# A change to a kernel

A Trainium2 kernel in Tile. Each change is traced through the code before it is run; then its result is given, and at the end why.

## The reference

~~~python
import math
import jax, jax.numpy as jnp
from jax import lax
import numpy as np
D_MODEL = 1024
BATCH = 1
SEQ = 1024
DEPTH = 1
CHUNK = 64
N_MIXERS = 2
EXPAND = 2
D_INNER = EXPAND * D_MODEL
SC_WIDTH = 3
SSD_HEAD_DIM = 64
SSD_HEADS = D_INNER // SSD_HEAD_DIM
SSD_GROUPS = 8
SSD_HPG = SSD_HEADS // SSD_GROUPS
SSD_STATE = 128
SSD_CONV = 4
SSD_XBC = D_INNER + 2 * SSD_GROUPS * SSD_STATE
SSD_IN = D_INNER + SSD_XBC + SSD_HEADS
N_SC_LAYERS = (DEPTH + N_MIXERS - 1) // N_MIXERS
N_SSD_LAYERS = DEPTH // N_MIXERS
EPS = 1e-6
kernel_name = "hybrid_shortconv_ssd_sandwich"
def rms_norm(x, g):
    xf = x.astype(jnp.float32)
    y = xf * lax.rsqrt(jnp.mean(xf * xf, axis=-1, keepdims=True) + EPS)
    return (y * g.astype(jnp.float32)).astype(x.dtype)
def causal_dwconv(u, w):
    width, ch = w.shape
    return lax.conv_general_dilated(
        u, w[:, None, :].astype(u.dtype), window_strides=(1,),
        padding=[(width - 1, 0)], dimension_numbers=("NWC", "WIO", "NWC"),
        feature_group_count=ch)
def short_conv_mixer(u, w_in, conv_w, w_out):
    z, bg, cg, v = jnp.split(u @ w_in.astype(u.dtype), 4, axis=-1)
    y = bg * causal_dwconv(cg * v, conv_w) * jax.nn.silu(z)
    return y @ w_out.astype(u.dtype)
def ssd_chunked(x, dt, a, bm, cm):
    bsz, seqlen = x.shape[0], x.shape[1]
    nc = seqlen // CHUNK
    x = x.astype(jnp.float32).reshape(bsz, nc, CHUNK, SSD_GROUPS, SSD_HPG, SSD_HEAD_DIM)
    dt = dt.reshape(bsz, nc, CHUNK, SSD_GROUPS, SSD_HPG)
    a = a.reshape(SSD_GROUPS, SSD_HPG)
    bm = bm.astype(jnp.float32).reshape(bsz, nc, CHUNK, SSD_GROUPS, SSD_STATE)
    cm = cm.astype(jnp.float32).reshape(bsz, nc, CHUNK, SSD_GROUPS, SSD_STATE)
    a_cum = jnp.cumsum(dt * a, axis=2)
    xdt = x * dt[..., None]
    ac = jnp.moveaxis(a_cum, 2, -1)
    seg = ac[..., :, None] - ac[..., None, :]
    mask = jnp.tril(jnp.ones((CHUNK, CHUNK), dtype=bool))
    decay = jnp.exp(jnp.where(mask, seg, -jnp.inf))
    cb = jnp.einsum("bclgn,bcsgn->bcgls", cm, bm)
    y_diag = jnp.einsum("bcgkls,bcsgkp->bclgkp", cb[:, :, :, None] * decay, xdt)
    decay_states = jnp.exp(a_cum[:, :, -1:] - a_cum)
    states = jnp.einsum("bclgn,bclgk,bclgkp->bcgkpn", bm, decay_states, xdt)
    chunk_decay = jnp.exp(a_cum[:, :, -1])
    def step(h, inp):
        s, d = inp
        return h * d[..., None, None] + s, h
    h0 = jnp.zeros((bsz, SSD_GROUPS, SSD_HPG, SSD_HEAD_DIM, SSD_STATE), jnp.float32)
    _, h_prev = lax.scan(step, h0, (jnp.moveaxis(states, 1, 0), jnp.moveaxis(chunk_decay, 1, 0)))
    h_prev = jnp.moveaxis(h_prev, 0, 1)
    y_off = jnp.einsum("bclgn,bcgkpn,bclgk->bclgkp", cm, h_prev, jnp.exp(a_cum))
    return (y_diag + y_off).reshape(bsz, seqlen, SSD_HEADS, SSD_HEAD_DIM)
def ssd_mixer(u, w_in, conv_w, conv_b, dt_bias, a_log, d_skip, norm_w, w_out):
    bsz, seqlen, _ = u.shape
    proj = u @ w_in.astype(u.dtype)
    z = proj[..., :D_INNER]
    xbc = proj[..., D_INNER:D_INNER + SSD_XBC]
    dt_raw = proj[..., D_INNER + SSD_XBC:]
    xbc = jax.nn.silu(causal_dwconv(xbc, conv_w) + conv_b.astype(u.dtype))
    gn = SSD_GROUPS * SSD_STATE
    xs = xbc[..., :D_INNER]
    bm = xbc[..., D_INNER:D_INNER + gn]
    cm = xbc[..., D_INNER + gn:]
    dt = jax.nn.softplus(dt_raw.astype(jnp.float32) + dt_bias.astype(jnp.float32))
    a = -jnp.exp(a_log.astype(jnp.float32))
    y = ssd_chunked(xs, dt, a, bm, cm)
    y = y + d_skip.astype(jnp.float32)[:, None] * xs.astype(jnp.float32).reshape(
        bsz, seqlen, SSD_HEADS, SSD_HEAD_DIM)
    yg = (y.reshape(bsz, seqlen, D_INNER) * jax.nn.silu(z.astype(jnp.float32)))
    yg = yg.reshape(bsz, seqlen, SSD_GROUPS, D_INNER // SSD_GROUPS)
    yg = yg * lax.rsqrt(jnp.mean(yg * yg, axis=-1, keepdims=True) + EPS)
    yg = yg.reshape(bsz, seqlen, D_INNER) * norm_w.astype(jnp.float32)
    return yg.astype(u.dtype) @ w_out.astype(u.dtype)
def setup_inputs(seed: int = 0) -> dict:
    key = jax.random.key(seed)
    ks = jax.random.split(key, 16)
    f32 = jnp.float32
    x = jax.random.normal(ks[0], (BATCH, SEQ, D_MODEL), f32)
    pre_norm = 1.0 + 0.02 * jax.random.normal(ks[1], (DEPTH, D_MODEL), f32)
    post_norm = 1.0 + 0.02 * jax.random.normal(ks[2], (DEPTH, D_MODEL), f32)
    sc_w_in = jax.random.normal(ks[3], (N_SC_LAYERS, D_MODEL, 4 * D_INNER), f32) * D_MODEL ** -0.5
    sc_conv_w = jax.random.normal(ks[4], (N_SC_LAYERS, SC_WIDTH, D_INNER), f32) * SC_WIDTH ** -0.5
    sc_w_out = jax.random.normal(ks[5], (N_SC_LAYERS, D_INNER, D_MODEL), f32) * D_INNER ** -0.5
    ssd_w_in = jax.random.normal(ks[6], (N_SSD_LAYERS, D_MODEL, SSD_IN), f32) * D_MODEL ** -0.5
    ssd_conv_w = jax.random.normal(ks[7], (N_SSD_LAYERS, SSD_CONV, SSD_XBC), f32) * SSD_CONV ** -0.5
    ssd_conv_b = 0.01 * jax.random.normal(ks[8], (N_SSD_LAYERS, SSD_XBC), f32)
    dt0 = jnp.exp(jax.random.uniform(ks[9], (N_SSD_LAYERS, SSD_HEADS), f32,
                                     math.log(1e-3), math.log(1e-1)))
    ssd_dt_bias = dt0 + jnp.log(-jnp.expm1(-dt0))
    ssd_a_log = jnp.log(jax.random.uniform(ks[10], (N_SSD_LAYERS, SSD_HEADS), f32, 1.0, 16.0))
    ssd_d_skip = 1.0 + 0.1 * jax.random.normal(ks[11], (N_SSD_LAYERS, SSD_HEADS), f32)
    ssd_norm = 1.0 + 0.02 * jax.random.normal(ks[12], (N_SSD_LAYERS, D_INNER), f32)
    ssd_w_out = jax.random.normal(ks[13], (N_SSD_LAYERS, D_INNER, D_MODEL), f32) * D_INNER ** -0.5
    return {"x": x, "pre_norm": pre_norm, "post_norm": post_norm,
            "sc_w_in": sc_w_in, "sc_conv_w": sc_conv_w, "sc_w_out": sc_w_out,
            "ssd_w_in": ssd_w_in, "ssd_conv_w": ssd_conv_w, "ssd_conv_b": ssd_conv_b,
            "ssd_dt_bias": ssd_dt_bias, "ssd_a_log": ssd_a_log, "ssd_d_skip": ssd_d_skip,
            "ssd_norm": ssd_norm, "ssd_w_out": ssd_w_out}
def reference(x, pre_norm, post_norm, sc_w_in, sc_conv_w, sc_w_out, ssd_w_in, ssd_conv_w,
              ssd_conv_b, ssd_dt_bias, ssd_a_log, ssd_d_skip, ssd_norm, ssd_w_out):
    h = x
    for i in range(DEPTH):
        u = rms_norm(h, pre_norm[i])
        j = i // N_MIXERS
        if i % N_MIXERS == 0:
            m = short_conv_mixer(u, sc_w_in[j], sc_conv_w[j], sc_w_out[j])
        else:
            m = ssd_mixer(u, ssd_w_in[j], ssd_conv_w[j], ssd_conv_b[j], ssd_dt_bias[j],
                          ssd_a_log[j], ssd_d_skip[j], ssd_norm[j], ssd_w_out[j])
        h = h + rms_norm(m, post_norm[i])
    return h
_drawn_inputs = setup_inputs
def setup_inputs(seed=0):
    import zlib
    import numpy as np
    out = dict(_drawn_inputs(seed))
    spreads = {}
    factors = {}
    for name, (base, spread) in spreads.items():
        noise = np.random.default_rng([zlib.crc32(name.encode()), seed]).standard_normal(out[name].shape)
        drawn = base * np.exp(spread * noise) if base else spread * noise
        out[name] = __import__('jax').numpy.asarray(drawn.astype(out[name].dtype))
    for name, factor in factors.items():
        out[name] = (out[name] * factor).astype(out[name].dtype)
    return out
~~~

## The kernel

This version passes the check below.

~~~python
from contextlib import ExitStack
import concourse.bass as bass
import concourse.tile as tile
from concourse import mybir
from concourse.masks import make_identity
from concourse._compat import with_exitstack
F32 = mybir.dt.float32
F32R = mybir.dt.float32r
BF16 = mybir.dt.bfloat16
AF = mybir.ActivationFunctionType
ALU = mybir.AluOpType
EPS = 1e-6
WARM = 14
@with_exitstack
def kernel_body(
    ctx: ExitStack,
    tc: tile.TileContext,
    x: bass.AP,
    pre_norm: bass.AP,
    post_norm: bass.AP,
    w_in: bass.AP,
    conv_w: bass.AP,
    w_out: bass.AP,
    out: bass.AP,
):
    nc = tc.nc
    P = 128
    _, L, D = x.shape
    CI = w_out.shape[1]
    NT = L // P
    NK = D // P
    NC = CI // P
    HB = 512
    NE = D // HB
    TAPS = conv_w.shape[1]
    KH = NK // 2
    TH = NT // 2
    Z, BG, CG, V = 0, 1, 2, 3
    assert L == 2 * HB and D == 2 * HB and NK == NT == 8
    xf = x.rearrange("b l d -> (b l) d")
    of = out.rearrange("b l d -> (b l) d")
    wiv = w_in[0].rearrange("(k p) n -> p k n", p=P)
    wov = w_out[0].rearrange("(c p) n -> p c n", p=P)
    const = ctx.enter_context(tc.tile_pool(name="const", bufs=1))
    small = ctx.enter_context(tc.tile_pool(name="small", bufs=2))
    up = ctx.enter_context(tc.tile_pool(name="up", bufs=7))
    wp = ctx.enter_context(tc.tile_pool(name="wp", bufs=3))
    raw = ctx.enter_context(tc.tile_pool(name="raw", bufs=3))
    psum = ctx.enter_context(tc.tile_pool(name="psum", bufs=8, space=bass.MemoryType.PSUM))
    dram = ctx.enter_context(tc.tile_pool(name="dram", bufs=1, space=bass.MemoryType.DRAM))
    ctx.enter_context(tc.manual_schedule())
    def bank(name):
        return psum.tile([P, HB], F32, tag="bank", name=name)
    def flat(t):
        return t.rearrange("p a b -> p (a b)")
    ident = const.tile([P, P], F32, tag="ident", name="ident")
    eps_t = const.tile([P, 1], F32, tag="eps_t", name="eps_t")
    cw = const.tile([P, TAPS * NC], F32, tag="cw", name="cw")
    CH = NC // 2
    SK = {"c": 0, "e": 1, "f": 2, "d": 3}
    TK = {"d": 0, "e": 1, "g": 2, "c": 3}
    y_d = dram.tile([P, NC, L], F32, tag="y_d", name="y_d")
    s_d = dram.tile([P, 4, CH, HB], F32, tag="s_d", name="s_d")
    t_d = dram.tile([P, 4, CH, HB], F32, tag="t_d", name="t_d")
    def rstd_start(ss, name, n=1):
        sd = small.tile([P, n], F32, tag=f"sd{n}", name=f"sd_{name}")
        nc.scalar.activation(sd, ss, AF.Sqrt, bias=eps_t)
        return sd, ss, name, n
    def rstd_finish(started):
        sd, ss, name, n = started
        def col(tag):
            return small.tile([P, n], F32, tag=f"{tag}{n}", name=f"{tag}_{name}")
        ve, r0, r2, nt, hr, rs = (col(tag) for tag in ("ve", "r0", "r2", "nt", "hr", "rs"))
        nc.vector.tensor_scalar(ve, ss, EPS, None, op0=ALU.add)
        nc.vector.reciprocal(r0, sd)
        nc.vector.tensor_mul(r2, r0, r0)
        nc.vector.tensor_scalar(hr, r0, -0.5, None, op0=ALU.mult)
        nc.vector.tensor_mul(nt, r2, ve)
        nc.vector.scalar_tensor_tensor(rs, nt, 3.0, hr, op0=ALU.subtract, op1=ALU.mult)
        return rs
    PAIRS = [(c, tys) for c in range(NC) for tys in ((CG, V), (Z, BG))]
    raws, sums, wt = {}, {}, {}
    def fetch(p, rows=(0, 1)):
        if p >= len(PAIRS):
            return
        c, tys = PAIRS[p]
        if p not in raws:
            raws[p] = raw.tile([P, 2, NK, P], F32, tag="raw", name=f"raw_{p}")
        for n in rows:
            c0 = tys[n] * CI + c * P
            nc.sync.dma_start(raws[p][:, n], wiv[:, :, c0 : c0 + P])
    def add_s(p, part):
        if p >= len(PAIRS):
            return
        r = raws[p]
        a11, a12, a21, a22 = (flat(r[:, n, k * KH : (k + 1) * KH]) for n in (0, 1) for k in (0, 1))
        if part == 0:
            sums[p] = raw.tile([P, 4, HB], F32, tag="sum", name=f"sum_{p}", bufs=1)
        s = sums[p]
        if part == 0:
            nc.gpsimd.tensor_add(s[:, 1], a21, a22)
            nc.gpsimd.tensor_sub(s[:, 0], s[:, 1], a11)
        else:
            nc.gpsimd.tensor_sub(s[:, 2], a11, a21)
            nc.gpsimd.tensor_sub(s[:, 3], a12, s[:, 0])
    def split(src, hi, lo):
        nc.scalar.copy(hi, src)
        nc.vector.tensor_sub(lo, src, hi.bitcast(F32))
    def split_w(p, part):
        if p >= len(PAIRS):
            return
        n = 2 * HB if part < 3 else HB
        tag = "w8" if part < 3 else "w4"
        t = wp.tile([P, 2, n], F32R, tag=tag, name=f"w{part}_{p}", bufs=3 if part < 3 else 2)
        if part == 0:
            src = flat(raws[p][:, 0])
        elif part == 3:
            src = flat(raws[p][:, 1, KH:])
        else:
            src = flat(sums[p][:, 2 * (part - 1) : 2 * part])
        split(src, t[:, 0], t[:, 1])
        wt[p, part] = t
    WHERE = {"a": (0, 0), "b": (0, HB), "c": (1, 0), "e": (1, HB), "d": (2, 0), "f": (2, HB), "g": (3, 0)}
    ORDER = "abcedfg"
    UH, UL = {}, {}
    def new_u(i):
        u = up.tile([P, 2, KH, HB], F32R, tag="u", name=f"u_{i}")
        UH[i], UL[i] = u[:, 0], u[:, 1]
    for i in ORDER[:-1]:
        new_u(i)
    banks = {}
    def product(p, i, ks=None):
        part, off = WHERE[i]
        w = wt[p, part]
        which = {"b": "y", "e": "v", "f": "v"}.get(i, "x")
        first = i in "abe"
        if first and (p, which) not in banks:
            banks[p, which] = bank(f"p{which}_{p}")
        ps = banks[p, which]
        for k in range(KH) if ks is None else ks:
            hi = w[:, 0, off + k * P : off + (k + 1) * P]
            lo = w[:, 1, off + k * P : off + (k + 1) * P]
            last = k == KH - 1
            nc.tensor.matmul(ps, lo, UH[i][:, k], start=first and k == 0, stop=False, skip_group_check=True)
            nc.tensor.matmul(ps, hi, UL[i][:, k], start=False, stop=False, skip_group_check=True)
            nc.tensor.matmul(ps, hi, UH[i][:, k], start=False, stop=last, skip_group_check=True)
    sn, cvs = {}, {}
    def snap(p, i):
        t = snp.tile([P, HB], F32, tag="sn", name=f"sn{i}_{p}", bufs=5)
        nc.scalar.copy(t, banks[p, "v" if i == "e" else "x"])
        sn[p, i] = t
    def tap(c, j):
        i = j * NC + c
        return cw[:, i : i + 1]
    def after(p, i):
        c = p // 2
        x_, v_ = banks[p, "x"], banks.get((p, "v"))
        if i in "ace":
            snap(p, i)
        if i == "b":
            t = sn[p, "a"]
            nc.vector.tensor_add(t, banks[p, "y"], t)
            if p % 2:
                nc.scalar.activation(t, t, AF.Silu)
        elif i == "d":
            t = sn[p, "e"]
            nc.vector.tensor_add(t, x_, t)
            if p % 2:
                nc.gpsimd.tensor_mul(t, t, cvs[c][:, HB:])
        elif i == "f":
            t = sn[p, "c"]
            nc.vector.tensor_add(t, v_, t)
            if p % 2:
                nc.scalar.activation(t, t, AF.Silu)
                nc.gpsimd.tensor_mul(cvs[c][:, HB:], t, sn[p, "e"])
            else:
                nc.gpsimd.tensor_mul(gpad[:, TAPS - 1 + HB :], t, sn[p, "e"])
        elif i == "g":
            if p % 2:
                cv = cvs[c][:, :HB]
                nc.vector.tensor_mul(cv, x_, cv)
                nc.vector.tensor_mul(cv, cv, sn[p, "a"])
                y_done(c, cvs.pop(c))
            else:
                nc.vector.tensor_mul(gpad[:, TAPS - 1 : TAPS - 1 + HB], x_, sn[p, "a"])
                conv(c)
    ys = {}
    def fetch_ys(c):
        ys[c] = raw.tile([P, 4, HB], F32, tag="raw", name=f"ys_{c}")
        nc.sync.dma_start(flat(ys[c][:, :2]), y_d[:, c - CH])
    def y_done(c, cv):
        nc.sync.dma_start(y_d[:, c], cv)
        a, b = cv[:, :HB], cv[:, HB:]
        if c < CH:
            ys[c] = raw.tile([P, 4, HB], F32, tag="raw", name=f"ys_{c}")
            nc.vector.tensor_sub(ys[c][:, 0], a, b)
            nc.sync.dma_start(s_d[:, SK["d"], c], ys.pop(c)[:, 0])
        else:
            t = ys.pop(c)
            nc.vector.tensor_add(t[:, 1], t[:, 1], b)
            nc.vector.tensor_sub(t[:, 0], t[:, 1], t[:, 0])
            nc.vector.tensor_sub(t[:, 2], a, t[:, 0])
            nc.sync.dma_start(s_d[:, :3, c - CH], t[:, :3])
    ts = {}
    def fetch_t(j):
        ts[j] = raw.tile([P, 4, HB], F32, tag="raw", name=f"t_{j}")
        nc.sync.dma_start(ts[j].rearrange("p (k e) d -> p k (e d)", k=2), wov[:, j :: CH])
    def add_t(j):
        t = ts.pop(j)
        nc.vector.tensor_sub(t[:, 1], t[:, 1], t[:, 0])
        nc.vector.tensor_sub(t[:, 3], t[:, 3], t[:, 1])
        nc.vector.tensor_sub(t[:, 0], t[:, 3], t[:, 0])
        nc.vector.tensor_sub(t[:, 2], t[:, 2], t[:, 3])
        nc.sync.dma_start(t_d[:, :, j], t)
    idle = small.tile([P, P], F32, tag="idle", name="idle", bufs=1)
    nc.vector.memset(idle, 0.0)
    nc.gpsimd.memset(eps_t, EPS)
    make_identity(nc, ident)
    mixed = ExitStack()
    snp = mixed.enter_context(tc.tile_pool(name="snp", bufs=1, reuse_waits="tile"))
    head = ExitStack()
    hp = head.enter_context(tc.tile_pool(name="head", bufs=1, reuse_waits="tile"))
    xa = hp.tile([P, TH, D], F32, tag="xa", name="xa")
    bt = flat(xa).rearrange("p (q k l) -> p q k l", q=2, k=KH)
    xb = up.tile([P, TH, D], F32, tag="u", name="xb")
    xs = [xa[:, t] for t in range(TH)] + [xb[:, t] for t in range(TH)]
    rows = wp.tile([P, 2 + TH, P], F32, tag="w4", name="rows", bufs=2)
    grow, cw_rows = rows[:NK, 0], rows[: TAPS * NC, 1]
    junk = wp.tile([P, D], F32, tag="w4", name="junk", bufs=2)
    sq = small.tile([P, NT], F32, tag="sq", name="sq", bufs=1)
    gcol = small.tile([P, NK], F32, tag="gcol", name="gcol", bufs=1)
    dg = rows[:, 2:]
    def load_x(t):
        nc.sync.dma_start(xs[t], xf[t * P : (t + 1) * P, :])
    nc.scalar.dma_start(grow, pre_norm.rearrange("a (k p) -> (a k) p", p=P))
    for t in range(TH):
        load_x(t)
    fetch(0)
    for t in range(TH, NT):
        load_x(t)
    fetch(1)
    nc.sync.dma_start(cw_rows, conv_w[0].rearrange("t (c p) -> (t c) p", p=P))
    fetch(2)
    warm = small.tile([P, 1], F32, tag="sd1", name="warm")
    nc.scalar.activation(warm, eps_t, AF.Sqrt)
    pw = bank("pw")
    def stir(n):
        for _ in range(n):
            nc.tensor.matmul(pw[:, :P], idle, idle, start=True, stop=True, skip_group_check=True)
    def square(t):
        nc.scalar.activation(junk, xs[t], AF.Square, scale=D ** -0.5, accum_out=sq[:, t : t + 1])
    def square_v(t):
        nc.vector.scalar_tensor_tensor(
            flat(UL["e"][:, :2]), xs[t], 1.0 / D, xs[t], op0=ALU.mult, op1=ALU.mult, accum_out=sq[:, t : t + 1]
        )
    def pre_rstd(ts):
        return rstd_finish(rstd_start(sq[:, ts[0] : ts[-1] + 1], f"pre{ts[0]}", len(ts)))
    pk = {}
    def turn(k, t):
        if (k, t // TH) not in pk:
            pk[k, t // TH] = bank(f"pk_{k}_{t // TH}")
        dst = pk[k, t // TH][:, t % TH * P : (t % TH + 1) * P]
        src = xs[t][:, k * P : (k + 1) * P]
        if t < TH:
            nc.tensor.matmul(dst, src, dg[:, t], start=True, stop=True, skip_group_check=True)
        else:
            nc.tensor.transpose(dst, src, ident)
    def col(k):
        return xb[:, :, k * P : (k + 1) * P]
    def by_tile(a):
        return a.rearrange("p (t l) -> p t l", t=TH)
    def high(i, kk, src, k):
        nc.scalar.activation(UH[i][:, kk], src, AF.Copy, scale=gcol[:, k : k + 1])
    def low(i, kk, src, k):
        nc.vector.scalar_tensor_tensor(
            UL[i][:, kk], src, gcol[:, k : k + 1], UH[i][:, kk].bitcast(F32), op0=ALU.mult, op1=ALU.subtract
        )
    plain_w = {}
    def tile_plain(p, n):
        if (p, n) == (1, 1):
            plain_w[p, n] = raw.tile([P, 2, D], F32R, tag="sum", name=f"wn{n}_{p}", bufs=1)
        else:
            plain_w[p, n] = wp.tile([P, 2, D], F32R, tag="w8", name=f"wn{n}_{p}", bufs=3)
    def high_plain(p, n):
        tile_plain(p, n)
        nc.scalar.copy(plain_w[p, n][:, 0], flat(raws[p][:, n]))
    def low_plain(p, n):
        t = plain_w[p, n]
        nc.vector.tensor_sub(t[:, 1], flat(raws[p][:, n]), t[:, 0].bitcast(F32))
    def plain(p, n, half, part, kks=range(4)):
        i = "abef"[2 * half + part]
        if (p, n, half) not in banks:
            banks[p, n, half] = bank(f"pp_{p}_{n}_{half}")
        ps, w = banks[p, n, half], plain_w[p, n]
        for kk in kks:
            k = part * KH + kk
            hi, lo = (w[:, h, k * P : (k + 1) * P] for h in (0, 1))
            nc.tensor.matmul(ps, hi, UH[i][:, kk], start=part == 0 and kk == 0, stop=False, skip_group_check=True)
            nc.tensor.matmul(ps, hi, UL[i][:, kk], start=False, stop=False, skip_group_check=True)
            nc.tensor.matmul(ps, lo, UH[i][:, kk], start=False, stop=kk == KH - 1, skip_group_check=True)
    def plain_snap(p, n):
        t = snp.tile([P, HB], F32, tag="sn", name=f"sp{n}_{p}", bufs=5)
        nc.scalar.copy(t, banks[p, n, 0])
        sn[p, n] = t
    def plain_add(p, n):
        nc.vector.tensor_add(sn[p, n], banks[p, n, 1], sn[p, n])
    def rebuild(q, js=(0, 1)):
        for j in js:
            ks = slice(2 * j, 2 * j + 2)
            i = "ab"[q]
            nc.vector.tensor_add(bt[:, q, ks], UH[i][:, ks].bitcast(F32), UL[i][:, ks].bitcast(F32))
    stir(WARM)
    for t in range(TH):
        square(t)
        rs = pre_rstd([t])
        nc.vector.tensor_scalar(dg[:, t], ident, rs, None, op0=ALU.mult)
        for k in range(NK - 1 if t < 2 else KH):
            turn(k, t)
        if t == 0:
            pg = pw[:, P : P + NK]
            nc.tensor.transpose(pg, grow, ident[:NK, :NK])
        if t == 1:
            nc.vector.tensor_copy(gcol, pg)
            stir(2)
    high_plain(0, 0)
    low_plain(0, 0)
    def read_k(k):
        i, kk = "ab"[k // KH], k % KH
        high(i, kk, pk[k, 0], k)
        low(i, kk, pk[k, 0], k)
    for k in range(KH):
        read_k(k)
    high_plain(0, 1)
    low_plain(0, 1)
    for k in range(KH):
        plain(0, 0, 0, 0, [k])
        for t in (2, 3) if k < KH - 1 else range(TH):
            turn(k + KH, t)
    read_k(4)
    plain_snap(0, 0)
    plain(0, 1, 0, 0)
    for k in (5, 6, 7):
        read_k(k)
    plain_snap(0, 1)
    plain(0, 0, 0, 1)
    plain(0, 1, 0, 1)
    high_plain(1, 0)
    rebuild(0, [0])
    square(TH)
    square_v(TH + 1)
    low_plain(1, 0)
    square(TH + 2)
    square_v(TH + 3)
    rs2 = pre_rstd(list(range(TH, NT)))
    high_plain(1, 1)
    for j in range(TH):
        x2 = xs[TH + j]
        if j % 2:
            nc.vector.tensor_scalar(x2, x2, rs2[:, j : j + 1], None, op0=ALU.mult)
        else:
            nc.scalar.activation(x2, x2, AF.Copy, scale=rs2[:, j : j + 1])
    low_plain(1, 1)
    rebuild(0, [1])
    def turn2(kk):
        for k in (kk, kk + KH):
            for t in range(TH, NT):
                turn(k, t)
    def second(kk):
        t1, t2 = col(kk), col(kk + KH)
        p12, p22 = pk[kk, 1], pk[kk + KH, 1]
        g1, g2 = gcol[:, kk : kk + 1], gcol[:, kk + KH : kk + KH + 1]
        nc.vector.scalar_tensor_tensor(t1, by_tile(p12), g1, by_tile(bt[:, 0, kk]), op0=ALU.mult, op1=ALU.subtract)
        high("f", kk, p22, kk + KH)
        nc.vector.scalar_tensor_tensor(t2, by_tile(p22), g2, t1, op0=ALU.mult, op1=ALU.subtract)
        nc.scalar.copy(by_tile(UH["e"][:, kk]), t1)
        low("f", kk, p22, kk + KH)
        nc.vector.tensor_sub(by_tile(UL["e"][:, kk]), t1, by_tile(UH["e"][:, kk]).bitcast(F32))
    for kk, (n, part) in enumerate(((0, 0), (1, 0), (0, 1), (1, 1))):
        plain(1, n, 0, part)
        turn2(kk)
        second(kk)
        if part == 0:
            plain_snap(1, n)
    def cols4(q, j):
        ks = slice((q * KH + 2 * j) * P, (q * KH + 2 * j + 2) * P)
        return xb[:, :, ks].rearrange("p t (k l) -> p k t l", k=2)
    def halves(a, j):
        return a[:, 2 * j : 2 * j + 2].rearrange("p k (t l) -> p k t l", t=TH)
    def t_split(i, src):
        for j in range(2):
            hi, lo = (halves(u[i], j) for u in (UH, UL))
            nc.scalar.copy(hi, src(j))
            nc.vector.tensor_sub(lo, src(j), hi.bitcast(F32))
    def t_sub(q):
        for j in range(2):
            b, t2 = halves(bt[:, q], j), cols4(1, j)
            if q == 0:
                nc.vector.tensor_sub(b, t2, b)
            else:
                nc.vector.tensor_sub(b, b, t2)
    for kks in ((0, 1, 2), (3,)):
        for n in (0, 1):
            plain(1, n, 1, 0, kks)
    for n in (0, 1):
        plain(1, n, 1, 1)
    t_split("c", lambda j: cols4(1, j))
    t_sub(0)
    t_split("d", lambda j: halves(bt[:, 0], j))
    plain_add(1, 0)
    rebuild(1)
    plain_add(1, 1)
    t_sub(1)
    new_u("g")
    add_s(2, 0)
    split_w(2, 0)
    t_split("g", lambda j: halves(bt[:, 1], j))
    pc = bank("pcw")
    nc.tensor.transpose(pc[:, : TAPS * NC], cw_rows, ident[: TAPS * NC, : TAPS * NC])
    nc.scalar.copy(cw, pc[:, : TAPS * NC])
    head.close()
    tmp = mixed.enter_context(tc.tile_pool(name="tmp", bufs=1, reuse_waits="tile"))
    gpad = tmp.tile([P, TAPS - 1 + L], F32, tag="gpad", name="gpad")
    nc.vector.memset(gpad[:, : TAPS - 1], 0.0)
    fetch(3)
    for n in (0, 1):
        for part in (0, 1):
            plain(0, n, 1, part)
    add_s(2, 1)
    split_w(2, 3)
    split_w(2, 1)
    split_w(2, 2)
    plain_add(0, 0)
    plain_add(0, 1)
    def conv(c):
        cv = tmp.tile([P, L], F32, tag="cv", name=f"cv_{c}", bufs=2)
        nc.scalar.activation(cv, gpad[:, :L], AF.Copy, scale=tap(c, 0))
        for j in range(1, TAPS):
            nc.vector.scalar_tensor_tensor(
                cv, gpad[:, j : j + L], tap(c, j), cv, op0=ALU.mult, op1=ALU.add
            )
        cvs[c] = cv
    def first_chunk(i):
        if i == "b":
            g = gpad[:, TAPS - 1 : TAPS - 1 + HB]
            nc.scalar.copy(g, banks[0, 0, 0])
            nc.vector.tensor_mul(g, banks[0, 1, 0], g)
            nc.vector.tensor_mul(gpad[:, TAPS - 1 + HB :], sn[0, 0], sn[0, 1])
        elif i == "c":
            conv(0)
        elif i == "e":
            cv, z = cvs.pop(0), banks[1, 0, 0]
            nc.scalar.activation(z, z, AF.Silu)
            nc.scalar.activation(sn[1, 0], sn[1, 0], AF.Silu)
            nc.vector.tensor_mul(cv[:, :HB], banks[1, 1, 0], cv[:, :HB])
            nc.vector.tensor_mul(cv[:, :HB], z, cv[:, :HB])
            nc.gpsimd.tensor_mul(cv[:, HB:], cv[:, HB:], sn[1, 1])
            nc.gpsimd.tensor_mul(cv[:, HB:], cv[:, HB:], sn[1, 0])
            y_done(0, cv)
    OUT = [(i, h) for i in "adbcefg" for h in (0, 1)]
    UNITS = [(side, i, h) for i, h in OUT for side in "uy"]
    CQ = CH // 2
    fetched, OP = [], {}
    def fetch_unit():
        n = len(fetched)
        if n >= len(UNITS):
            return
        side, i, h = UNITS[n]
        js = slice(h * CQ, (h + 1) * CQ)
        far = slice(CH + h * CQ, CH + (h + 1) * CQ)
        if side == "u":
            plain_u = {"a": wov[:, js, :HB], "b": wov[:, far, :HB], "f": wov[:, far, HB:]}
            src = plain_u[i] if i in plain_u else t_d[:, TK[i], js]
        else:
            plain_y = {"a": y_d[:, js, :HB], "b": y_d[:, far, :HB], "g": y_d[:, far, HB:]}
            src = plain_y[i] if i in plain_y else s_d[:, SK[i], js]
        tag, bufs = ("sum", 1) if n % 4 == 3 else ("raw", 3)
        r = raw.tile([P, CQ, HB], F32, tag=tag, name=f"r{side}_{i}{h}", bufs=bufs)
        nc.sync.dma_start(r, src)
        fetched.append(r)
    def split_unit():
        n = len(OP)
        if n >= len(UNITS):
            return
        side, i, h = UNITS[n]
        t = up.tile([P, 2, CQ, HB], F32R, tag="u", name=f"o{side}_{i}{h}")
        for q in (slice(0, CQ // 2), slice(CQ // 2, CQ)):
            split(flat(fetched[n][:, q]), flat(t[:, 0, q]), flat(t[:, 1, q]))
        OP[side, i, h] = t
    END = len(PAIRS) - 1
    T0 = 4
    for p in range(2, len(PAIRS)):
        c, odd = p // 2, p % 2
        k = p - T0
        for i in ORDER:
            if odd and i == "f" and c >= CH:
                fetch_ys(c)
            product(p, i)
            after(p, i)
            if p == 2:
                first_chunk(i)
            q = p + 1
            if i == "a" and p < END:
                add_s(q, 0)
                if p + 2 <= END:
                    fetch(p + 2)
            if p == END - 1 and i in "ac":
                fetch_unit()
            if p == END:
                split_unit()
                fetch_unit()
            elif i == "b":
                split_w(q, 0)
                add_s(q, 1)
            elif i == "e":
                split_w(q, 1)
                if 0 <= k < 2 * CH:
                    if odd:
                        add_t(k // 2)
                    else:
                        fetch_t(k // 2)
            elif i == "f":
                split_w(q, 2)
            elif i == "g":
                split_w(q, 3)
    mixed.close()
    p2 = ctx.enter_context(tc.tile_pool(name="p2", bufs=1, reuse_waits="tile"))
    fetch_unit()
    gpost = wp.tile([P, D], F32, tag="w4", name="gpost", bufs=2)
    nc.sync.dma_start(gpost, post_norm.broadcast_to([P, D]))
    xr = wp.tile([P, 2, D], F32, tag="w8", name="xr", bufs=3)
    acc = p2.tile([P, 3, TH, HB], F32, tag="acc", name="acc")
    c22 = wp.tile([P, TH, HB], F32, tag="w8", name="c22", bufs=3)
    jk = [p2.tile([P, HB], BF16, tag="jk", name="jk")]
    so = small.tile([P, NT, NE], F32, tag="so", name="so", bufs=1)
    P_, Q_, C11 = (acc[:, j] for j in range(3))
    ob = {}
    def out_mm(i, h, q):
        first = h == 0 and i != "f"
        which = "v" if i in "ef" else i
        if (which, q) not in ob:
            ob[which, q] = bank(f"po_{which}{q}")
        ps, u, y = ob[which, q], OP["u", i, h], OP["y", i, h]
        for k in range(CQ):
            hi, lo = (y[:, z, k, q * P : (q + 1) * P] for z in (0, 1))
            last = h == 1 and k == CQ - 1
            nc.tensor.matmul(ps, lo, u[:, 0, k], start=first and k == 0, stop=False, skip_group_check=True)
            nc.tensor.matmul(ps, hi, u[:, 1, k], start=False, stop=False, skip_group_check=True)
            nc.tensor.matmul(ps, hi, u[:, 0, k], start=False, stop=last, skip_group_check=True)
    def halves_of(t):
        q = t % TH
        return (C11[:, q], P_[:, q]) if t < TH else (Q_[:, q], c22[:, q])
    def norm_square(t, e):
        nc.scalar.activation(jk[0], halves_of(t)[e], AF.Square, scale=D ** -0.5, accum_out=so[:, t, e : e + 1])
    def load_res(t):
        nc.sync.dma_start(xr[:, t % 2], xf[t * P : (t + 1) * P, :])
    def store(t, e, src):
        nc.sync.dma_start(of[t * P : (t + 1) * P, e * HB : (e + 1) * HB], src)
    def finish(t):
        ss = small.tile([P, 1], F32, tag="ss", name=f"ss_{t}")
        nc.vector.tensor_add(ss, so[:, t, 0:1], so[:, t, 1:2])
        rs = rstd_finish(rstd_start(ss, f"post{t}"))
        for e, o in enumerate(halves_of(t)):
            es = slice(e * HB, (e + 1) * HB)
            nc.vector.scalar_tensor_tensor(o, o, rs, gpost[:, es], op0=ALU.mult, op1=ALU.mult)
            nc.gpsimd.tensor_add(o, o, xr[:, t % 2, es])
            store(t, e, o)
    def finish_last(t):
        ss = small.tile([P, 1], F32, tag="ss", name=f"ss_{t}")
        early, late = halves_of(t)[1], halves_of(t)[0]
        nc.vector.tensor_add(ss, so[:, t, 0:1], so[:, t, 1:2])
        started = rstd_start(ss, f"post{t}")
        nc.vector.tensor_mul(late, late, gpost[:, :HB])
        rs = rstd_finish(started)
        for e, o in ((0, late), (1, early)):
            es = slice(e * HB, (e + 1) * HB)
            nc.vector.scalar_tensor_tensor(o, o, rs, xr[:, t % 2, es], op0=ALU.mult, op1=ALU.add)
            store(t, e, o)
    def combine(i, q):
        ps = ob["v" if i in "ef" else i, q]
        if i == "a":
            nc.scalar.copy(P_[:, q], ps)
        elif i == "d":
            nc.vector.tensor_add(Q_[:, q], ps, P_[:, q])
        elif i == "b":
            nc.vector.tensor_add(C11[:, q], ps, P_[:, q])
            norm_square(q, 0)
        elif i == "c":
            nc.vector.tensor_add(P_[:, q], ps, P_[:, q])
            nc.vector.tensor_add(Q_[:, q], ps, Q_[:, q])
        elif i == "e":
            nc.vector.tensor_add(c22[:, q], ps, Q_[:, q])
            norm_square(q + TH, 1)
            if q == TH - 1:
                nc.vector.tensor_mul(c22[:, q], c22[:, q], gpost[:, HB:])
        elif i == "f":
            nc.vector.tensor_add(P_[:, q], ps, P_[:, q])
            norm_square(q, 1)
            finish(q)
            load_res(q + 2)
        else:
            nc.vector.tensor_add(Q_[:, q], ps, Q_[:, q])
            norm_square(q + TH, 0)
            if q < TH - 1:
                finish(q + TH)
                if q + TH + 2 < NT:
                    load_res(q + TH + 2)
            else:
                finish_last(q + TH)
    for n, (i, h) in enumerate(OUT[:-2]):
        if (i, h) == ("f", 0):
            load_res(0)
            load_res(1)
        for q in range(TH):
            out_mm(i, h, q)
        if n > 0:
            for _ in "uy":
                split_unit()
                fetch_unit()
        if h == 1:
            for q in range(TH):
                combine(i, q)
    split_unit()
    for q in range(TH):
        for h in (0, 1):
            out_mm("g", h, q)
        combine("g", q)
_INS = ["x", "pre_norm", "post_norm", "sc_w_in", "sc_conv_w", "sc_w_out"]
def kernel(**inputs):
    import numpy as np
    import concourse.bacc as bacc
    from concourse.bass_utils import run_bass_kernel_spmd
    nc = bacc.Bacc("TRN2", target_bir_lowering=False, num_devices=1)
    arrays, args = {}, []
    for name in _INS:
        a = np.ascontiguousarray(inputs[name])
        arrays[f"in_{name}"] = a
        args.append(
            nc.dram_tensor(f"in_{name}", a.shape, mybir.dt.from_np(a.dtype), kind="ExternalInput").ap()
        )
    shape = arrays["in_x"].shape
    args.append(nc.dram_tensor("out_0", shape, F32, kind="ExternalOutput").ap())
    with tile.TileContext(nc) as tc:
        kernel_body(tc, *args)
    r = run_bass_kernel_spmd(nc, [arrays], core_ids=[0])
    return r.results[0]["out_0"]
~~~

## The check

Each version is built for the chip and then run in the instruction-level simulator with its race detector on. The run must end, and the outputs must be finite and agree with the reference within bounds. A version can fail by a data race, a semaphore race, a deadlock, NaN or inf, wrong values, a read of memory that it has not written, or a refusal by the build. The simulator fills memory that was never written with NaN and refuses most reads of bytes that still belong to an earlier tile. Tile gives a tile its slot at its first write; tiles of one tag take their slots in the order in which the code first writes them, while other ready work may be reordered; a deadlock over slots is found when the kernel is built.

## Change 1, to the kernel above

~~~diff
--- before.py
+++ after.py
@@ -66,12 +66,12 @@
         sd = small.tile([P, n], F32, tag=f"sd{n}", name=f"sd_{name}")
         nc.scalar.activation(sd, ss, AF.Sqrt, bias=eps_t)
         return sd, ss, name, n
-    def rstd_finish(started):
+    def rstd_finish(started, more=EPS):
         sd, ss, name, n = started
         def col(tag):
             return small.tile([P, n], F32, tag=f"{tag}{n}", name=f"{tag}_{name}")
         ve, r0, r2, nt, hr, rs = (col(tag) for tag in ("ve", "r0", "r2", "nt", "hr", "rs"))
-        nc.vector.tensor_scalar(ve, ss, EPS, None, op0=ALU.add)
+        nc.vector.tensor_scalar(ve, ss, more, None, op0=ALU.add)
         nc.vector.reciprocal(r0, sd)
         nc.vector.tensor_mul(r2, r0, r0)
         nc.vector.tensor_scalar(hr, r0, -0.5, None, op0=ALU.mult)
@@ -184,33 +184,36 @@
             else:
                 nc.vector.tensor_mul(gpad[:, TAPS - 1 : TAPS - 1 + HB], x_, sn[p, "a"])
                 conv(c)
-    ys = {}
-    def fetch_ys(c):
-        ys[c] = raw.tile([P, 4, HB], F32, tag="raw", name=f"ys_{c}")
-        nc.sync.dma_start(flat(ys[c][:, :2]), y_d[:, c - CH])
+    done = {}
     def y_done(c, cv):
         nc.sync.dma_start(y_d[:, c], cv)
-        a, b = cv[:, :HB], cv[:, HB:]
+        done[c] = cv
+    def fetch_s(c):
+        if c >= CH:
+            done[c] = done[c], raw.tile([P, 4, HB], F32, tag="raw", name=f"s_{c}")
+            nc.sync.dma_start(flat(done[c][1][:, :2]), y_d[:, c - CH])
+    def add_y(c):
         if c < CH:
-            ys[c] = raw.tile([P, 4, HB], F32, tag="raw", name=f"ys_{c}")
-            nc.vector.tensor_sub(ys[c][:, 0], a, b)
-            nc.sync.dma_start(s_d[:, SK["d"], c], ys.pop(c)[:, 0])
-        else:
-            t = ys.pop(c)
-            nc.vector.tensor_add(t[:, 1], t[:, 1], b)
+            cv = done.pop(c)
+            t = tmp.tile([P, HB], F32, tag="s3", name=f"s3_{c}")
+            nc.vector.tensor_sub(t, cv[:, :HB], cv[:, HB:])
+            nc.sync.dma_start(s_d[:, SK["d"], c], t)
+        else:
+            cv, t = done.pop(c)
+            nc.vector.tensor_add(t[:, 1], t[:, 1], cv[:, HB:])
             nc.vector.tensor_sub(t[:, 0], t[:, 1], t[:, 0])
-            nc.vector.tensor_sub(t[:, 2], a, t[:, 0])
+            nc.vector.tensor_sub(t[:, 2], cv[:, :HB], t[:, 0])
             nc.sync.dma_start(s_d[:, :3, c - CH], t[:, :3])
     ts = {}
     def fetch_t(j):
         ts[j] = raw.tile([P, 4, HB], F32, tag="raw", name=f"t_{j}")
         nc.sync.dma_start(ts[j].rearrange("p (k e) d -> p k (e d)", k=2), wov[:, j :: CH])
-    def add_t(j):
+    def add_t(j, eng):
         t = ts.pop(j)
-        nc.vector.tensor_sub(t[:, 1], t[:, 1], t[:, 0])
-        nc.vector.tensor_sub(t[:, 3], t[:, 3], t[:, 1])
-        nc.vector.tensor_sub(t[:, 0], t[:, 3], t[:, 0])
-        nc.vector.tensor_sub(t[:, 2], t[:, 2], t[:, 3])
+        eng.tensor_sub(t[:, 1], t[:, 1], t[:, 0])
+        eng.tensor_sub(t[:, 3], t[:, 3], t[:, 1])
+        eng.tensor_sub(t[:, 0], t[:, 3], t[:, 0])
+        eng.tensor_sub(t[:, 2], t[:, 2], t[:, 3])
         nc.sync.dma_start(t_d[:, :, j], t)
     idle = small.tile([P, P], F32, tag="idle", name="idle", bufs=1)
     nc.vector.memset(idle, 0.0)
@@ -487,23 +490,24 @@
             split(flat(fetched[n][:, q]), flat(t[:, 0, q]), flat(t[:, 1, q]))
         OP[side, i, h] = t
     END = len(PAIRS) - 1
-    T0 = 4
+    TODO = {p: p // 2 - 2 for p in range(4, 4 + 2 * CH - 2, 2)}
+    TODO[2 * CH + 1] = CH - 1
     for p in range(2, len(PAIRS)):
-        c, odd = p // 2, p % 2
-        k = p - T0
+        q, prev = p + 1, p // 2 - 1
         for i in ORDER:
-            if odd and i == "f" and c >= CH:
-                fetch_ys(c)
             product(p, i)
             after(p, i)
             if p == 2:
                 first_chunk(i)
-            q = p + 1
             if i == "a" and p < END:
                 add_s(q, 0)
+                if p in TODO:
+                    fetch_t(TODO[p])
                 if p + 2 <= END:
                     fetch(p + 2)
-            if p == END - 1 and i in "ac":
+                if p % 2 == 0 and p > 2:
+                    fetch_s(prev)
+            if p == END - 1 and i in "cd":
                 fetch_unit()
             if p == END:
                 split_unit()
@@ -511,17 +515,18 @@
             elif i == "b":
                 split_w(q, 0)
                 add_s(q, 1)
+                if p in TODO:
+                    add_t(TODO[p], nc.gpsimd if p % 2 else nc.vector)
+                if p == 3 or p % 2 == 0 and p > 2:
+                    add_y(prev)
             elif i == "e":
                 split_w(q, 1)
-                if 0 <= k < 2 * CH:
-                    if odd:
-                        add_t(k // 2)
-                    else:
-                        fetch_t(k // 2)
             elif i == "f":
                 split_w(q, 2)
             elif i == "g":
                 split_w(q, 3)
+    fetch_s(NC - 1)
+    add_y(NC - 1)
     mixed.close()
     p2 = ctx.enter_context(tc.tile_pool(name="p2", bufs=1, reuse_waits="tile"))
     fetch_unit()
@@ -555,26 +560,36 @@
         nc.sync.dma_start(xr[:, t % 2], xf[t * P : (t + 1) * P, :])
     def store(t, e, src):
         nc.sync.dma_start(of[t * P : (t + 1) * P, e * HB : (e + 1) * HB], src)
+    def weigh(t):
+        e = t < TH
+        o = halves_of(t)[1 - e]
+        nc.vector.tensor_mul(o, o, gpost[:, (1 - e) * HB : (2 - e) * HB])
     def finish(t):
-        ss = small.tile([P, 1], F32, tag="ss", name=f"ss_{t}")
-        nc.vector.tensor_add(ss, so[:, t, 0:1], so[:, t, 1:2])
-        rs = rstd_finish(rstd_start(ss, f"post{t}"))
-        for e, o in enumerate(halves_of(t)):
-            es = slice(e * HB, (e + 1) * HB)
-            nc.vector.scalar_tensor_tensor(o, o, rs, gpost[:, es], op0=ALU.mult, op1=ALU.mult)
-            nc.gpsimd.tensor_add(o, o, xr[:, t % 2, es])
-            store(t, e, o)
-    def finish_last(t):
-        ss = small.tile([P, 1], F32, tag="ss", name=f"ss_{t}")
-        early, late = halves_of(t)[1], halves_of(t)[0]
-        nc.vector.tensor_add(ss, so[:, t, 0:1], so[:, t, 1:2])
-        started = rstd_start(ss, f"post{t}")
-        nc.vector.tensor_mul(late, late, gpost[:, :HB])
-        rs = rstd_finish(started)
-        for e, o in ((0, late), (1, early)):
-            es = slice(e * HB, (e + 1) * HB)
-            nc.vector.scalar_tensor_tensor(o, o, rs, xr[:, t % 2, es], op0=ALU.mult, op1=ALU.add)
-            store(t, e, o)
+        early = 0 if t < TH else 1
+        late, rest = 1 - early, t < NT - 1
+        o, r = halves_of(t), xr[:, t % 2].rearrange("p (e d) -> p e d", e=NE)
+        gl = gpost[:, late * HB : (late + 1) * HB]
+        ss, sl = sums_of[t], so[:, t, late : late + 1]
+        sd = small.tile([P, 1], F32, tag="sd1", name=f"sd_post{t}")
+        nc.scalar.activation(sd, sl, AF.Sqrt, bias=ss)
+        if not rest:
+            nc.vector.tensor_mul(o[late], o[late], gl)
+        rs = rstd_finish((sd, sl, f"post{t}", 1), ss)
+        if rest:
+            nc.vector.scalar_tensor_tensor(o[late], o[late], rs, gl, op0=ALU.mult, op1=ALU.mult)
+            nc.gpsimd.tensor_add(o[late], o[late], r[:, late])
+        else:
+            nc.vector.scalar_tensor_tensor(o[late], o[late], rs, r[:, late], op0=ALU.mult, op1=ALU.add)
+            store(t, late, o[late])
+        nc.vector.scalar_tensor_tensor(o[early], o[early], rs, r[:, early], op0=ALU.mult, op1=ALU.add)
+        store(t, early, o[early])
+        if rest:
+            store(t, late, o[late])
+    sums_of = {}
+    def start_sum(t, e):
+        ss = small.tile([P, 1], F32, tag="ss", name=f"ss_{t}", bufs=NT)
+        nc.vector.tensor_scalar(ss, so[:, t, e : e + 1], EPS, None, op0=ALU.add)
+        sums_of[t] = ss
     def combine(i, q):
         ps = ob["v" if i in "ef" else i, q]
         if i == "a":
@@ -584,28 +599,26 @@
         elif i == "b":
             nc.vector.tensor_add(C11[:, q], ps, P_[:, q])
             norm_square(q, 0)
+            weigh(q)
+            start_sum(q, 0)
         elif i == "c":
             nc.vector.tensor_add(P_[:, q], ps, P_[:, q])
             nc.vector.tensor_add(Q_[:, q], ps, Q_[:, q])
         elif i == "e":
             nc.vector.tensor_add(c22[:, q], ps, Q_[:, q])
             norm_square(q + TH, 1)
-            if q == TH - 1:
-                nc.vector.tensor_mul(c22[:, q], c22[:, q], gpost[:, HB:])
+            weigh(q + TH)
+            start_sum(q + TH, 1)
         elif i == "f":
             nc.vector.tensor_add(P_[:, q], ps, P_[:, q])
             norm_square(q, 1)
-            finish(q)
-            load_res(q + 2)
         else:
             nc.vector.tensor_add(Q_[:, q], ps, Q_[:, q])
             norm_square(q + TH, 0)
-            if q < TH - 1:
-                finish(q + TH)
-                if q + TH + 2 < NT:
-                    load_res(q + TH + 2)
-            else:
-                finish_last(q + TH)
+    def finish_row(t):
+        finish(t)
+        if t + 2 < NT:
+            load_res(t + 2)
     for n, (i, h) in enumerate(OUT[:-2]):
         if (i, h) == ("f", 0):
             load_res(0)
@@ -619,11 +632,14 @@
         if h == 1:
             for q in range(TH):
                 combine(i, q)
-    split_unit()
+                if i == "f" and q > 0:
+                    finish_row(q - 1)
+    finish_row(TH - 1)
     for q in range(TH):
         for h in (0, 1):
             out_mm("g", h, q)
         combine("g", q)
+        finish_row(q + TH)
 _INS = ["x", "pre_norm", "post_norm", "sc_w_in", "sc_conv_w", "sc_w_out"]
 def kernel(**inputs):
     import numpy as np
~~~

### Trace

1. Inventory, in diff order.
- `rstd_finish` gains `more=EPS`, which feeds `ve`.
- `fetch_ys` goes; `y_done` stores and keeps `cv` in `done`; `fetch_s` and `add_y` are new, with an `s3` tile in `tmp` and `s_{c}` in tag `raw`.
- `add_t` takes an engine.
- The pair loop replaces `T0`/`k` with `TODO`, moves `fetch_t`/`add_t`, adds `fetch_s`/`add_y`, and moves two `fetch_unit` calls from "ac" to "cd". A last `fetch_s`/`add_y` follows the loop.
- The tail gets `weigh`, a new `finish`, `start_sum` (tag `ss`, 8 bufs) and `finish_row`; `finish_last` goes.
- `combine` changes its calls; the last `split_unit()` goes.

2. `TODO`. CH = 8, NC = 16, 32 pairs, END = 31. `range(4, 18, 2)` gives p = 4..16 with j = 0..6, and `TODO[17] = 7`. Every j of 0..7 is fetched at "a" and summed at "b" of the same p. Neither p is END, so the `elif i == "b"` branch is reached. Every `t_d` column is therefore written by p = 17, well before the first `t_d` unit is fetched in p = 31.

3. Is `done` always filled before it is read? Chunk 0: `y_done(0, cv)` at p = 2 "e", `add_y(0)` at p = 3 "b" (prev = 3 // 2 - 1 = 0). Chunk 1: `y_done` at p = 3 "g", `add_y(1)` at p = 4 "b". Middle: chunk 8 ends at p = 17 "g"; p = 18 "a" runs `fetch_s(8)`, which makes the tuple, and "b" unpacks it. Last in the loop: p = 30, prev = 14. Chunk 15 ends at p = 31 "g" and is served by `fetch_s(NC - 1)` and `add_y(NC - 1)`. Chunk 7 at p = 16 takes the `c < CH` branch, where `done[7]` is still a bare `cv`. `fetch_s` sits under `if i == "a"`, so it runs once per p. The names agree throughout.

4. Values in `add_y`. Low chunk: `t = a - b` goes to `s_d[:, 3, c]`. High chunk: `t1 = t1 + b`, `t0 = t1 - t0`, `t2 = a - t0`, then rows 0..2 go out. These are the removed formulas, with `t[:, :2]` filled from `y_d[:, c - CH]`, stored at least eight chunks earlier. Row 3 of `t` is neither written nor sent. Same sums, later.

5. Does `cv` live too long? Tag `cv` has two slots. `cv_0` is last read at p = 3 "b"; `cv_1` is first written at p = 2 "g"; `cv_2` at p = 4 "g" follows both the store and `add_y(0)`. In general `cv_c` is last read at p = 2c+2 "b", and `cv_{c+1}` starts at p = 2c+2 "g". Two slots are enough. `cv_15` is read before `mixed.close()`.

6. Does tag `raw` (3 slots) cycle? `raw_p` is last read by `split_w(p, 3)` at p-1 "g". At p = 4 "a": `t_0` and `raw_6` are taken, only `raw_5` is live, so two are free. At p = 17: `raw_18` is live, `t_7` and `raw_19` are taken. At p = 18: `raw_19` is live, `t_7` finished at 17 "b", and `raw_20` and `s_8` are taken. At p = 30: there is no `fetch(32)`; `raw_31` is live and `s_14` is taken at "a" and read at "b". Units 0 and 1 come at "c" and "d", when `raw_30` and `s_14` have had all their readers. Fetching at "a" would have left one slot fewer, and it no longer does.

7. p = 31: each letter splits unit n and fetches n+2. Unit 3 and unit 7 take `sum`; `sum_31` was last read at 30 "f", and unit 3 was split at "e" before unit 7 is fetched at "f". After "g", units 7 (`sum`) and 8 (`raw`) are live. `s_15` takes a free `raw` slot, is consumed, and unit 9 follows. Nothing waits on a later instruction, so no cycle forms.

8. Do the units read finished DRAM? Units 0..8 are fetched before `add_y(15)`: sides of "a", "d", and u of "b". Of these, y "d" reads `s_d[:, 3]`, complete at p = 16. y "a" reads `y_d` chunks 0..7. Unit 9 (y "b" h0), unit 11 (chunks 12..15) and the "c", "e", "f" rows of `s_d` come after `add_y(15)`. In order.

9. Is the dropped `split_unit()` needed? There are 28 units. Seven are split at p = 31, and 11 trips with two calls give 22, so 29 calls against 28. The removed one returned at once.

10. Tail algebra. Rows t < 4: half 0 is squared at "b", half 1 at "f". Rows t >= 4: half 1 at "e", half 0 at "g". `weigh`: for t < 4, `e` is True, so index 0 and `gpost[:, 0:HB]`; otherwise index 1 and `gpost[:, HB:2*HB]`. It follows `norm_square`, so the squares are of unweighted values. Does anything use the weighted half later? `C11` and `c22` appear in no later branch of `combine`: "c", "f" and "g" touch `P_` and `Q_` only.

11. `start_sum` gives `so[early] + EPS`; `Sqrt` of `sl` with bias `ss` is the root of the whole sum plus EPS; `ve = sl + ss` through a [P,1] fp32 pointer scalar, which the Trainium skill's VectorE page allows. The Newton step is unchanged. Eight `ss` tiles are live together after "e", and the tag has `bufs=NT` = 8. The late half is `o*rs*g` plus residual, the early half `(o*g)*rs` plus residual. Row 7 multiplies late by `gl` first, then by `rs`. Each half gets its weight once.

12. Residual slots. `load_res(0)` and `(1)` come before "f" h0. `finish_row(0)` runs after `combine("f", 1)` and then loads row 2 into slot 0; row 3 is finished before "g" and loads row 5; row 5 loads row 7; rows 6 and 7 load none. Each `finish(t)` reads `xr[:, t % 2]` before it is refilled, and Tile orders the overwrite after the GpSimd and Vector reads. All eight rows are stored in both halves.

13. Operands. GpSimd gets only SBUF tiles: `t` in `add_t` at p = 17, and `o[late]` and `xr` in `finish`. None is PSUM, which the skill's PSUM page forbids it. All starts are at partition 0.

14. Space, near the limit. `up` 114688, `w8` 24576, `w4` 8192, `raw` 24576, `sum` 8192: 180224. `snp` 10240 and `head` 16384 give 206848. `const` is about 736; `small` about 512 + 128 + 896 + 256 at 32-byte padding, some 1792. About 209376 against about 212,800. `tmp` with `s3` is 4128 + 8192 + 2048 = 14368, below the `head` it follows. `p2` is 25600, below `snp` plus `head`. The growth that counts is six `ss` columns, at most 192 bytes. It fits.

15. Weighing. No fault was met. The riskiest new access is `s_15`/`add_y(15)` between the last pair and the output phase; `add_y(NC - 1)` standing before `mixed.close()` and the next `fetch_unit()` closes it, with two `raw` slots free. A pass is forecast.

Verdict before the run: it passes the check (chance of passing: 93 in 100).

### Result

The version passed the check. It also gave the right result on a Trainium2 chip.

## Why change 1 passed

A near version produced NaN or inf:

~~~text
NonfiniteError: s_d_81 has 65536 nan elements, 25%
~~~

From that version to this one:

~~~diff
--- before.py
+++ after.py
@@ -518,5 +518,5 @@
                 if p in TODO:
                     add_t(TODO[p], nc.gpsimd if p % 2 else nc.vector)
-                if p % 2 == 0 and p > 2:
+                if p == 3 or p % 2 == 0 and p > 2:
                     add_y(prev)
             elif i == "e":
~~~

The place most likely to break is chunk 0. The change moves the `s_d[:, SK["d"], c]` store out of `y_done` into `add_y`, called at "b" when `p % 2 == 0 and p > 2`. Those trips give `prev` = 1 (p = 4) to 14 (p = 30), and the call after the loop gives 15. Chunk 0 fits none. At p = 2, "b" comes before the "e" at which `first_chunk` runs `y_done(0, cv)`. `if p == 3 or p % 2 == 0 and p > 2:` fills the gap: 3 // 2 - 1 = 0.

The near version lacks `p == 3`, so `add_y(0)` never runs and `s_d[:, 3, 0]` is never written. That is 128 × 512 = 65536 elements. The read is likely the y side of unit ("d", 0), `s_d[:, SK[i], js]` with `js` 0 to 3: 128 × 4 × 512 = 262144 elements, of which 65536 is the message's 25%. The message names only `s_d_81`, not the reading instruction.

The deciding rules come from the code, where each chunk needs one `add_y`, and from the check, which fills unwritten memory with NaN. In the kernel before the change, the store sat in `y_done`, which every chunk calls.

The trace in hindsight. The forecast was right. Step 3 decided it: it ran `add_y` for chunk 0 at p = 3 "b" by itself, then chunks 1, 8, 7, 14 and 15, so the line missing from the near version was checked. Step 2 did the same for `TODO`, and step 5 showed that `cv_0` outlives its delay within two slots. The recount agrees: 29 split calls against 28 units, 209376 bytes against about 212,800. The pass settles the slot and space doubts of steps 6, 7 and 14 for the build, and the chip run gave the right result. Step 15 named `add_y(NC - 1)` as the riskiest access, whereas the near fault lay at the other end, chunk 0.

To carry over. When a store that every call made is moved to a delayed step under a loop condition, list the indices which that condition and the calls after the loop produce, and check that the first and last chunks are both among them.
